# A change to a kernel

A Trainium2 kernel in Tile. Each change is traced through the code before it is run; then its result is given, and at the end why.

## The inputs

From the reference program:

~~~python
D_MODEL = 1024
BATCH = 1
SEQ = 1024
DEPTH = 1
ML_HEADS = 4
ML_DIM = 64
ML_WIDTH = ML_HEADS * ML_DIM
ML_CHUNK = 64
CONV_W = 4
DA_HEADS = 4
DA_QK_DIM = 32
DA_V_DIM = 2 * DA_QK_DIM
DA_WIDTH = DA_HEADS * DA_V_DIM
NSA_HEADS = 8
NSA_GROUPS = 2
NSA_REP = NSA_HEADS // NSA_GROUPS
NSA_DIM = 64
NSA_WIDTH = NSA_HEADS * NSA_DIM
NSA_KV = NSA_GROUPS * NSA_DIM
CMP_BLOCK = 32
CMP_STRIDE = 16
CMP_HIDDEN = 4 * NSA_DIM
SEL_BLOCK = 64
SEL_TOPK = 16
WINDOW = 512
Q_BLOCK = 128
D_MIX = ML_WIDTH + DA_WIDTH + NSA_WIDTH
D_FF = 4 * D_MODEL
EPS = 1e-6
FORCE_SCORE = 1e4
IN_SIZES = (ML_WIDTH, ML_WIDTH, ML_WIDTH, ML_WIDTH, ML_HEADS, ML_HEADS,
            2 * DA_HEADS * DA_QK_DIM, 2 * DA_HEADS * DA_QK_DIM, DA_WIDTH,
            NSA_WIDTH, NSA_KV, NSA_KV, NSA_KV, NSA_KV, NSA_KV, NSA_KV, 3 * NSA_HEADS)
IN_COLS = sum(IN_SIZES)
kernel_name = 'hybrid_mlstm_diffattn_nsa_block'
F32 = jnp.float32
_drawn_inputs = setup_inputs
def setup_inputs(seed: int = 0) -> dict:
    key = jax.random.key(seed)
    ks = jax.random.split(key, 18)
    def nrm(k, shape, scale):
        return jax.random.normal(k, shape, F32) * scale
    x = nrm(ks[0], (BATCH, SEQ, D_MODEL), 1.0)
    norm1 = 1.0 + nrm(ks[1], (DEPTH, D_MODEL), 0.02)
    w_in = nrm(ks[2], (DEPTH, D_MODEL, IN_COLS), D_MODEL ** -0.5)
    ml_conv = nrm(ks[3], (DEPTH, CONV_W, 2 * ML_WIDTH), CONV_W ** -0.5)
    ig_bias = nrm(ks[4], (DEPTH, ML_HEADS), 0.1)
    fg_bias = jnp.linspace(3.0, 6.0, ML_HEADS, dtype=F32)[None, :] + nrm(ks[5], (DEPTH, ML_HEADS), 0.01)
    ml_gate_bias = jnp.concatenate([ig_bias, fg_bias], axis=-1)
    ml_norm = 1.0 + nrm(ks[6], (DEPTH, ML_WIDTH), 0.02)
    da_lambda = nrm(ks[7], (DEPTH, 4, DA_QK_DIM), 0.1)
    da_norm = 1.0 + nrm(ks[8], (DEPTH, DA_WIDTH), 0.02)
    nsa_pe = nrm(ks[9], (DEPTH, 2, CMP_BLOCK, NSA_DIM), 0.1)
    nsa_w1 = nrm(ks[10], (DEPTH, 2, CMP_BLOCK * NSA_DIM, CMP_HIDDEN), (CMP_BLOCK * NSA_DIM) ** -0.5)
    nsa_w2 = nrm(ks[11], (DEPTH, 2, CMP_HIDDEN, NSA_DIM), CMP_HIDDEN ** -0.5)
    w_out = nrm(ks[12], (DEPTH, D_MIX, D_MODEL), D_MIX ** -0.5)
    norm2 = 1.0 + nrm(ks[13], (DEPTH, D_MODEL), 0.02)
    w_ff1 = nrm(ks[14], (DEPTH, D_MODEL, D_FF), D_MODEL ** -0.5)
    w_ff2 = nrm(ks[15], (DEPTH, D_FF, D_MODEL), D_FF ** -0.5)
    final_norm = 1.0 + nrm(ks[16], (D_MODEL,), 0.02)
    return {'x': x, 'norm1': norm1, 'w_in': w_in, 'ml_conv': ml_conv, 'ml_gate_bias': ml_gate_bias,
            'ml_norm': ml_norm, 'da_lambda': da_lambda, 'da_norm': da_norm, 'nsa_pe': nsa_pe,
            'nsa_w1': nsa_w1, 'nsa_w2': nsa_w2, 'w_out': w_out, 'norm2': norm2,
            'w_ff1': w_ff1, 'w_ff2': w_ff2, 'final_norm': final_norm}
def setup_inputs(seed=0):
    import zlib
    import numpy as np
    out = dict(_drawn_inputs(seed))
    spreads = {}
    factors = {'ml_norm': 83.631,
     'da_norm': 110.864,
     'nsa_pe': 38.638,
     'norm2': 12.252,
     'final_norm': 23.56,
     'nsa_w1': 3.465,
     'nsa_w2': 2.956}
    for name, (base, spread) in spreads.items():
        noise = np.random.default_rng([zlib.crc32(name.encode()), seed]).standard_normal(out[name].shape)
        drawn = base * np.exp(spread * noise) if base else spread * noise
        out[name] = jnp.asarray(drawn.astype(out[name].dtype))
    for name, factor in factors.items():
        out[name] = (out[name] * factor).astype(out[name].dtype)
    return out
~~~

## The kernel

This version passes the check below. Parts that the changes do not touch are left out, as marked.

~~~python
import math
from contextlib import ExitStack
import concourse.bass as bass
import concourse.tile as tile
from concourse import mybir
from concourse._compat import with_exitstack
F32 = mybir.dt.float32
F32R = mybir.dt.float32r
BF16 = mybir.dt.bfloat16
AF = mybir.ActivationFunctionType
ALU = mybir.AluOpType
AX = mybir.AxisListType
PSUM = bass.MemoryType.PSUM
P = 128
S = 1024
D = 1024
NT = S // P
KT = D // P
# ... lines 19 to 22 left out
C_MLQ, C_MLK, C_MLV, C_MLO, C_MLI = 0, 256, 512, 768, 1024
C_DAQ, C_DAK, C_DAV = 1032, 1288, 1544
C_NSQ, C_KC, C_VC, C_KS, C_VS, C_KW, C_VW, C_NSG = 1800, 2312, 2440, 2568, 2696, 2824, 2952, 3080
def f32(ap):
    return ap.bitcast(F32)
# ... lines 28 to 49 left out
):
# ... lines 51 to 54 left out
    w_out_r = w_out[0].rearrange("(kt p) c -> p kt c", p=P)
    w1_r = w_ff1[0].rearrange("(kt p) c -> p kt c", p=P)
    w2_r = w_ff2[0].rearrange("(kt p) c -> p kt c", p=P)
    def rows_bc(src, n, off=0):
        return bass.AP(tensor=src.tensor, offset=src.offset + off, ap=[[0, P], [1, n]])
# ... lines 60 to 78 stand in the diff
        total = [sum(c for c, _ in st) / w for st, w in streams]
        while True:
            live = [i for i, (st, _) in enumerate(streams) if pos[i] < len(st)]
            if not live:
                return
            i = min(live, key=lambda z: done[z] / max(total[z], 1e-9))
            c, fn = streams[i][0][pos[i]]
            pos[i] += 1
            done[i] += c
            fn()
    def merged(*streams):
        res = []
        def rec(c, fn):
            return c, (lambda: res.append((c, fn)))
        merge(*[([rec(c, fn) for c, fn in st], w) for st, w in streams])
        return res
    def bank2(name, shape=(P, 1024)):
        return sc.tile(list(shape), F32, tag="sc", name=name)
    def small(name, n, dt=F32, p=P, bufs=None):
        return sm.tile([p, n], dt, tag=name, name=name, bufs=bufs)
    def hi_lo(src, hi, lo, scale=1.0):
        nc.scalar.activation(hi, src, AF.Copy, scale=scale)
        if scale == 1.0:
            nc.vector.tensor_tensor(lo, src, f32(hi), op=ALU.subtract)
        else:
            nc.vector.scalar_tensor_tensor(lo, src, scale, f32(hi), op0=ALU.mult, op1=ALU.subtract)
    ident = const.tile([P, P], F32, name="ident")
# ... lines 106 to 108 left out
    identb = const.tile([P, P], BF16, name="identb")
# ... lines 110 to 118 left out
    def norm_pre(name, xt, g_bc, t):
        junk = unit(f"{name}_j{t}")
        ss = small("n_ss", 1)
        nc.scalar.activation(junk, xt, AF.Square, accum_out=ss)
        r = rstd_of("n", ss, 1, D)
        nc.vector.scalar_tensor_tensor(junk, xt, r[:, 0:1], g_bc, op0=ALU.mult, op1=ALU.mult)
# ... lines 125 to 137 stand in the diff
    hTl = T_tiles("hTl")
    g1 = unit("g1")
    xts = []
# ... lines 141 to 146 left out
    def T_mov(tiles, kt, h):
        return tiles[h][kt // 2][:, kt % 2, :]
    def T_stat(tiles, kt, t):
        tt = t % 4
# ... lines 151 to 158 left out
    mlv = mlstk.enter_context(tc.tile_pool(name="mlv", bufs=1, side="right"))
    vaug = mlv.tile([P, NT, 4, 65], F32, name="vaug", bufs=1)
# ... lines 161 to 163 left out
    with tc.tile_pool(name="wA", bufs=1, side="right") as wA:
# ... lines 165 to 169 left out
        def w_split(name, raw, n, g0=None):
            wh = wA.tile([P, KT, NA], F32R, tag="hi", name=f"{name}_hi", bufs=2)
            wl = wA.tile([P, KT, NA], F32R, tag="lo", name=f"{name}_lo", bufs=2)
            for q in range(2):
                k = slice(4 * q, 4 * q + 4)
                hi_lo(raw[:, k, 0:n], wh[:, k, 0:n], wl[:, k, 0:n])
            if g0 is not None:
                hi_lo(wg[:, :, g0:g0 + 8], wh[:, :, n:n + 8], wl[:, :, n:n + 8])
# ... lines 178 to 184 stand in the diff
                    nc.tensor.matmul(pt[:, :NA], T_stat(a, kt, t), b[:, kt, :], start=(i == 0), stop=(i == 23))
                    i += 1
            evac(t, pt)
# ... lines 188 to 204 left out
        xs = [norm_pre("n1", xts[0], g1, 0)]
# ... lines 206 to 214 left out
        for nm, c0, g0, ev in (("pB", C_MLV, 0, evB), ("pC", C_DAV, 8, evC)):
# ... lines 216 to 220 left out
        w = w_split("pD", raw, 256, 16)
        for t in range(NT):
            w_tok("pD", w, t, evD)
# ... lines 224 to 230 stand in the diff
            nc.sync.dma_start(raw, w_in_r[:, :, c0:c0 + P])
            wh = wT.tile([P, KT, P], F32R, tag="hi", name=f"{name}_hi", bufs=2)
            wl = wT.tile([P, KT, P], F32R, tag="lo", name=f"{name}_lo", bufs=2)
            hi_lo(raw, wh, wl)
# ... lines 235 to 241 stand in the diff
                    nc.tensor.matmul(pt, a[:, kt, :], T_mov(b, kt, h), start=(i == 0), stop=(i == 23))
                    i += 1
            evac(h, pt)
        return [(0.1, load), (5.2, lambda: half(0)), (5.2, lambda: half(1))]
    def run(tasks):
        for _, fn in tasks:
            fn()
    def ahead(groups):
        res = []
        for i, g in enumerate(groups):
            if i == 0:
                res.append(g[0])
            if i + 1 < len(groups):
                res.append(groups[i + 1][0])
            res.extend(g[1:])
        return res
# ... lines 258 to 262 left out
    def ml_conv_silu(j):
        zp = unit(f"zp{j}")
        def ev(h, pt):
            nc.scalar.copy(zp[:, 512 * h:512 * h + 512], pt)
            if h == 0:
                return
            cv = unit(f"mlqk{j}")
            nc.vector.tensor_scalar(cv, zp, cw[:, j, 3:4], None, op0=ALU.mult)
            for d in range(1, 4):
                nc.vector.scalar_tensor_tensor(cv[:, d:S], zp[:, 0:S - d], cw[:, j, 3 - d:4 - d], cv[:, d:S],
# ... lines 273 to 279 stand in the diff
        dbg("mlq0", mlq[0]); dbg("mlk1", mlk[1]); dbg("gif", gif.rearrange("p a b -> p (a b)")); dbg("gns", gns.rearrange("p a b -> p (a b)"))
        dbg("dav1", dav[1].rearrange("p a b -> p (a b)"))
    gmix = const.tile([P, 512], F32, name="gmix")
# ... lines 283 to 299 left out
    NR = NT * 4
    identr = mlp.tile([NR, NR], F32R, name="identr", bufs=1)
# ... lines 302 to 313 left out
    nc.vector.tensor_scalar(l_a, fpre, -1.0, None, op0=ALU.mult)
    nc.vector.tensor_tensor(l_a, l_a, fpre, op=ALU.min)
    nc.scalar.activation(l_a, l_a, AF.Exp)
# ... lines 317 to 330 stand in the diff
    nc.vector.tensor_copy(uT, pr[0:NR, P:2 * P])
    cmx = mrow("cmx")
    zrow = mrow("zrow")
    nc.vector.memset(zrow, 0.0)
    nc.vector.tensor_tensor_scan(cmx, zrow, uT, -3.0e38, ALU.add, ALU.max)
# ... lines 336 to 342 stand in the diff
    nc.vector.tensor_copy(g1r, p1[0:1, 0:2 * NR])
    mp = mrow("mp", NR, 1)
    nc.vector.memset(mp, 0.0)
    mrd = mrow("mrd", NR, 1, F32R)
# ... lines 347 to 353 left out
    cm = mrow("cm", dt=F32R)
    nc.vector.tensor_scalar(cm, cmx, mcol[:, 0:1], None, op0=ALU.max)
    cmf = f32(cm)
    nc.vector.tensor_scalar(mcol[:, 1:2], cmf[:, P - 1:P], -1.0, None, op0=ALU.mult)
    er = mrow("er")
    nc.scalar.activation(er, cmf, AF.Exp, bias=mcol[:, 0:1], scale=-1.0)
# ... lines 360 to 366 stand in the diff
    nc.vector.tensor_copy(cols.rearrange("p a c h -> p (a c h)"), pcol[:, 0:3 * NR])
    nc.vector.tensor_scalar(cols[:, 1], cols[:, 1], 0.125, None, op0=ALU.mult)
    nc.vector.tensor_scalar(msk, msk, er[:, P - 1:P], None, op0=ALU.mult)
    nc.tensor.matmul(pcol[:, 128:128 + 2 * NT], par.rearrange("p a m -> p (a m)"), msk, start=True, stop=True)
    slast = mlp.tile([P, NT, 2], F32, name="slast", bufs=1)
    nc.vector.tensor_copy(slast.rearrange("p c j -> p (c j)"), pcol[:, 128:128 + 2 * NT])
    cst = [None]
# ... lines 374 to 397 stand in the diff
            nc.vector.tensor_tensor(kw_, pk[:, 0:256].rearrange("p (h d) -> p h d", h=4),
                                    cols[:, 1, c, :, None].to_broadcast([P, 4, 64]), op=ALU.mult)
        ml_st[c] = Wt, kw_
# ... lines 401 to 436 stand in the diff
        den = small("mlden", 4)
        nc.vector.scalar_tensor_tensor(den, num[:, :, 64], -1.0, num[:, :, 64], op0=ALU.mult, op1=ALU.max)
        nc.vector.tensor_tensor(den, den, cols[:, 2, c, :], op=ALU.max)
# ... lines 440 to 446 left out
        nc.sync.dma_start(yml_d[c * P:(c + 1) * P, :], yv)
    ml_tasks = [(2.0, lambda: ml_a(0))]
    for c in range(NT):
# ... lines 450 to 474 stand in the diff
                raws[nm] = [unit(f"{nm}T{g}") for g in range(2)]
            for g in range(2):
                dst = raws[nm][g]
                r = slice(64 * g, 64 * g + 64)
                eng = nc.scalar.copy if g == 0 else nc.vector.tensor_copy
                eng(dst[0:64, 512 * h:512 * h + 512], pt[r, :])
                if h == 0:
                    eng(dst[64:128, 0:511], pt[r, 1:512])
                else:
                    eng(dst[64:128, 511:1023], pt[r, :])
        return proj_T(nm, c0, ev)
# ... lines 486 to 499 left out
    def compress(v, nm):
        st = {}
        w1v = nsa_w1[0, v].rearrange("(a p) f -> p a f", p=P)
        def part(a4):
# ... lines 504 to 513 left out
            for aa in range(4):
                a = 4 * a4 + aa
                blk = small("blk", 2 * NCB)
                for g in range(2):
                    src = raws[nm][g].rearrange("p (c s) -> p c s", s=16)
# ... lines 519 to 522 left out
        def fin():
# ... lines 524 to 539 left out
            po = bank(f"cmpo{nm}", tag="ot")
# ... lines 541 to 552 left out
            else:
                for g in range(2):
                    for m in range(2):
                        nc.tensor.matmul(po[0:NCB, g * 64:(g + 1) * 64],
                                         hid[:, m * 2 * NCB + g * NCB:m * 2 * NCB + (g + 1) * NCB],
                                         w2c[:, 1, m, :], start=(m == 0), stop=(m == 1))
                for r in range(2):
                    nc.vector.tensor_scalar(vcs[64 * r:64 * r + NCB, r].rearrange("p g d -> p (g d)"),
# ... lines 561 to 571 stand in the diff
    mlstk.close()
    mdiag = const.tile([P, P], BF16, name="mdiag")
    nc.gpsimd.memset(mdiag, 0.0)
    nc.gpsimd.affine_select(out=mdiag, in_=mdiag, compare_op=ALU.is_ge, fill=NEG, base=0,
# ... lines 576 to 587 left out
    wk = wstk.enter_context(tc.tile_pool(name="wk", bufs=2, side="right"))
    yda = [unit(f"yda{i}", (P, 4, 256)) for i in range(2)]
    nlam = const.tile([P, 1], F32, name="nlam")
    def da_lam():
# ... lines 592 to 596 left out
        nc.vector.tensor_tensor(lp, l4[:, 0:4:2, :], l4[:, 1:4:2, :], op=ALU.mult)
        lam_s = small("lam_s", 2, bufs=1)
        nc.vector.tensor_reduce(lam_s, lp, axis=AX.X, op=ALU.add)
        nc.scalar.activation(lam_s, lam_s, AF.Exp)
        nc.vector.tensor_tensor(nlam, lam_s[:, 1:2], lam_s[:, 0:1], op=ALU.subtract)
# ... lines 602 to 628 stand in the diff
        qs = slice(qt * P, (qt + 1) * P)
# ... lines 630 to 650 stand in the diff
        nc.vector.reciprocal(cf, dens[:, 1:2])
        nc.vector.scalar_tensor_tensor(cf, cf, dens[:, 0:1], nlam, op0=ALU.mult, op1=ALU.mult)
        nc.vector.scalar_tensor_tensor(ps_[0][:, :kl], ps_[1][:, :kl], cf[:, 0:1], ps_[0][:, :kl],
                                       op0=ALU.mult, op1=ALU.add)
        st["att"].append(ps_[0])
# ... lines 656 to 662 stand in the diff
            for k in range(n):
                nc.tensor.transpose(pt[:, k * P:(k + 1) * P], st["att"][hh][:, (k0 + k) * P:(k0 + k + 1) * P], ident)
            a_ = wk.tile([P, 512], F32, tag="dPT", name=f"daPT{j}_{qt}_{k0}_{hh}", bufs=3)
            nc.scalar.copy(a_[:, :n * P], pt[:, :n * P])
            aT.append(a_)
        for k in range(n):
            kt = k0 + k
            for hh in range(2):
                h = 2 * j + hh
                nc.tensor.matmul(st["po"][64 * hh:64 * hh + 64, 0:P], dav[kt // 4][:, kt % 4, h * 64:(h + 1) * 64],
                                 aT[hh][:, k * P:(k + 1) * P], start=(kt == 0), stop=(kt == qt))
    def da_fin(j, qt, st):
        po = st["po"]
# ... lines 676 to 686 left out
    for j in range(2):
        for qt in range(NT):
            st = {}
            sc_t = [(0.12 * (qt + 1) + 0.2, lambda j=j, qt=qt, hh=hh, st=st: da_score(j, qt, hh, st)) for hh in range(2)]
            if j == 1 and qt == 0:
                sc_t.insert(0, (0.1, lambda: da_stack(1)))
            da_tasks += sc_t if prev is None else merged((sc_t, 1.0), (prev, 1.0))
# ... lines 694 to 734 stand in the diff
    def ns_cmp(qt):
        st = ns_st[qt]
        gt = gns[:, qt, :].rearrange("p (h b) -> p h b", b=3)
        sps = bank(f"nsc{qt}")
# ... lines 739 to 741 left out
            nc.tensor.matmul(o, st["QS"][:, h, :], kcs_h[:, g, :], start=True, stop=False)
            nc.tensor.matmul(o, st["QS"][:, h, :], kcs_l[:, g, :], start=False, stop=False)
# ... lines 744 to 749 left out
        for h in range(8):
            nc.scalar.activation(pc[:, h, :], sps[:, h * 64:(h + 1) * 64], AF.Exp, bias=nmc[:, h:h + 1],
                                 accum_out=dn[:, h:h + 1])
# ... lines 753 to 756 left out
        pt = bank(f"nscT{qt}")
# ... lines 758 to 761 left out
        py = bank(f"nscy{qt}")
# ... lines 763 to 769 left out
    def ns_max(qt):
        st = ns_st[qt]
        tasks = []
        for bi, br in enumerate(("s", "w")):
            k0, nk = ns_range(br, qt)
            kl = nk * P
            for pi, off in enumerate(range(0, kl, 512)):
                w = min(512, kl - off)
# ... lines 778 to 784 stand in the diff
                        if br == "w" and qt >= 4 and off == 0:
                            seq.append((identb, mtail, o, o + P))
                        if off + w == kl:
                            seq.append((identb, mdiag, o + w - P, o + w))
                        for z, (a, b, c0, c1) in enumerate(seq):
                            nc.tensor.matmul(mx_[:, c0:c1], a, b, start=(z == 0), stop=(z == len(seq) - 1))
                    n = len(hs)
                    dst = (st["nm"] if pi == 0 else st["nm2"])[:, 8 * bi + h0:8 * bi + h0 + n]
# ... lines 793 to 799 left out
        def rows():
            pt = bank(f"nsr{qt}")
            nc.tensor.transpose(pt[0:16, 0:P], st["nm"], ident)
# ... lines 803 to 808 left out
    def ns_attn(qt):
        st = ns_st[qt]
        units = [(bi, br, k) for bi, br in enumerate(("s", "w")) for k in range(ns_range(br, qt)[1])]
        tasks = []
# ... lines 813 to 825 stand in the diff
                                        pattern=[[0, 8], [1, P]], channel_multiplier=-1)
            if br == "w" and qt >= 4 and k == 0:
                nc.gpsimd.affine_select(out=pv, in_=pv, compare_op=ALU.is_gt, fill=0.0, base=0,
                                        pattern=[[0, 8], [-1, P]], channel_multiplier=1)
            st["p", br, k] = pT
        def pv_(bi, br, k):
            k0, nk = ns_range(br, qt)
            kt = k0 + k
# ... lines 834 to 840 stand in the diff
            if nk == 1:
# ... lines 842 to 851 stand in the diff
                st["oT", br] = oT
        for i, u in enumerate(units):
            tasks.append((0.9, lambda u=u: score(*u)))
            if i > 0:
                tasks.append((0.9, lambda u=units[i - 1]: pv_(*u)))
        tasks.append((0.9, lambda u=units[-1]: pv_(*u)))
        return tasks
    def ns_fin(qt):
        st = ns_st[qt]
        gt = gns[:, qt, :].rearrange("p (g r b) -> p g r b", g=2, b=3)
        pd = bank(f"nsd{qt}")
        for i, (br, g) in enumerate((b, g) for b in ("s", "w") for g in range(2)):
            nc.tensor.matmul(pd[32 * i:32 * i + 32, :], ones32, st["acc", br][:, g, :], start=True, stop=True)
        dsb = wk.tile([P, 4, P], F32, tag="tmp", name=f"dsb{qt}", bufs=2)
        nc.scalar.copy(dsb.rearrange("p r q -> p (r q)"), pd)
        pt = bank(f"nsdT{qt}", (P, 4, P))
        for r in range(4):
            nc.tensor.transpose(pt[:, r, :], dsb[:, r, :], ident)
        cf = st["cf"][:, 0:16].rearrange("p (b g r) -> p b g r", b=2, g=2)
        nc.vector.reciprocal(cf, pt.rearrange("p r (b g z) -> p b g r z", b=2, g=2)[:, :, :, :, 0])
        for bi in range(2):
            nc.vector.tensor_tensor(cf[:, bi], cf[:, bi], gt[:, :, :, 1 + bi], op=ALU.mult)
        y = ynsu[qt // 2][:, qt % 2, :]
        for bi, br in enumerate(("s", "w")):
            pt = bank(f"nsy{br}{qt}", (P, 4, P))
            for r in range(4):
                nc.tensor.transpose(pt[:, r, :], st["oT", br][:, r, :], ident)
            tmp = wk.tile([P, 2, 4, 64], F32, tag="tmp", name=f"ytmp{br}{qt}", bufs=2)
            nc.vector.tensor_tensor(tmp, pt.rearrange("p r (g d) -> p g r d", g=2),
                                    cf[:, bi, :, :, None].to_broadcast([P, 2, 4, 64]), op=ALU.mult)
# ... lines 882 to 888 stand in the diff
        if qt > 0:
            cur.insert(min(6, len(cur)), (3.0, lambda qt=qt: ns_fin(qt - 1)))
        ns_tasks += merged((cur, 1.0), (ns_max(qt + 1), 1.0)) if qt + 1 < NT else cur
    ns_tasks.append((3.0, lambda: ns_fin(NT - 1)))
    merge((ns_tasks, 1.0), (da_tasks, 1.0))
    mTh, mTl = [], []
    yml = [unit(f"ymlb{i}", (P, 4, 256)) for i in range(2)]
    for i in range(2):
        nc.sync.dma_start(yml[i], yml_d[i * 512:(i + 1) * 512, :].rearrange("(t p) c -> p t c", p=P))
    for qt in range(NT):
        hi = unit(f"mTh{qt}", (P, KT, P), F32R)
        lo = unit(f"mTl{qt}", (P, KT, P), F32R)
        for q in range(2):
            pt = bank(f"mT{qt}_{q}", (P, 4, P))
            for k in range(4):
                if q == 0:
                    src = (yml if k < 2 else yda)[qt // 4][:, qt % 4, (k % 2) * P:(k % 2 + 1) * P]
                else:
                    src = ynsu[qt // 2][:, qt % 2, k * P:(k + 1) * P]
                nc.tensor.transpose(pt[:, k, :], src, ident)
            hi_lo(pt, hi[:, 4 * q:4 * q + 4, :], lo[:, 4 * q:4 * q + 4, :])
# ... lines 910 to 915 left out
    with tc.tile_pool(name="wo", bufs=1, side="right") as wop:
        woh, wol = [], []
        for kt in range(KT):
# ... lines 919 to 927 left out
        for t in range(NT):
            nc.sync.dma_start(x2[t], x[t * P:(t + 1) * P, :])
# ... lines 930 to 936 stand in the diff
                        nc.tensor.matmul(pt, a[t][:, kt, :], b[kt][:, ns_], start=(i == 0), stop=(i == 23))
                        i += 1
                nc.vector.tensor_tensor(x2[t][:, ns_], x2[t][:, ns_], pt, op=ALU.add)
# ... lines 940 to 945 left out
            xs = norm_pre("n2", x2[t], g2, t)
# ... lines 947 to 950 left out
    def ff_load(c):
        fs = slice(c * FC, (c + 1) * FC)
        r1 = [ffp.tile([P, 4, FC], F32, tag="raw", name=f"f1r{c}_{i}", bufs=4) for i in range(2)]
        res = []
# ... lines 955 to 961 left out
    def ff_load2(c):
        res = []
        for i in range(2):
# ... lines 965 to 969 left out
            res.append((a, b))
        return res
    def ff1(c, w):
        res = []
# ... lines 974 to 991 stand in the diff
            res.append((ah, al))
        return res
    def ff2(c, act, w):
        for t in range(NT):
# ... lines 996 to 1002 stand in the diff
                        nc.tensor.matmul(pt, act[k][a][:, ts_], w[k][b][:, ns_], start=(i == 0), stop=(i == 5))
                        i += 1
                nc.vector.tensor_tensor(x2[t][:, ns_], x2[t][:, ns_], pt, op=ALU.add)
# ... lines 1006 to 1029 left out
def kernel(**inputs):
# ... lines 1031 to 1037 left out
    for name in _INS:
        a = _np.ascontiguousarray(inputs[name])
        arrays[f"in_{name}_dram"] = a
        args.append(nc.dram_tensor(f"in_{name}_dram", a.shape, _mybir.dt.from_np(a.dtype), kind="ExternalInput").ap())
    for i, (shape, dtype) in enumerate(_OUTS):
        dt = _mybir.dt.from_np(_np.dtype(dtype))
        args.append(nc.dram_tensor(f"out_{i}_dram", shape, dt, kind="ExternalOutput").ap())
# ... lines 1045 to 1048 left out
~~~

## The check

Each version is built for the chip and then run in the instruction-level simulator with its race detector on. The run must end, and the outputs must be finite and agree with the reference within bounds. A version can fail by a data race, a semaphore race, a deadlock, NaN or inf, wrong values, a read of memory that it has not written, or a refusal by the build. The simulator fills memory that was never written with NaN and refuses most reads of bytes that still belong to an earlier tile. Tile gives a tile its slot at its first write; tiles of one tag take their slots in the order in which the code first writes them, while other ready work may be reordered; a deadlock over slots is found when the kernel is built. The race detector takes semaphore waits and drains, with what follows from them, as order. Queue order serves between TensorE's matmuls and transposes, except in the row-tile case below; on another engine it does not order a compute instruction's write after an earlier compute instruction's read, whatever the distance. It also counts as data races, when nothing orders them, two engines on one PSUM bank and 32-partition quadrant, reads included; two matmuls from different row tiles of one tiling mode into one bank and quadrant; and two Pool instructions in which different Q7 cores both read or both write the same 16 partitions, the cores being counted from each operand's start partition. A wait on an engine's compute instruction covers its earlier compute instructions. Most reads of SBUF or PSUM bytes last written under another tensor's name are refused, padding included.

## Change 1, to the kernel above

~~~diff
--- before.py
+++ after.py
@@ -60,19 +60,36 @@
     const = ctx.enter_context(tc.tile_pool(name="const", bufs=1))
     sm = ctx.enter_context(tc.tile_pool(name="sm", bufs=3))
     up = ctx.enter_context(tc.tile_pool(name="up", bufs=33))
-    mm = ctx.enter_context(tc.tile_pool(name="mm", bufs=4, space=PSUM))
-    sc = ctx.enter_context(tc.tile_pool(name="sc", bufs=2, space=PSUM))
+    mm = ctx.enter_context(tc.tile_pool(name="mm", bufs=6, space=PSUM))
     dr = ctx.enter_context(tc.tile_pool(name="dr", bufs=1, space=bass.MemoryType.DRAM))
     yml_d = dr.tile([S, 256], F32, name="yml_d")
-    da1_d = dr.tile([2, P, S], F32, name="da1_d")
+    da_d = dr.tile([2, 2, 2, P, S], F32, name="da_d")
+    nq_d = dr.tile([2, 4, P, S], F32, name="nq_d")
     def unit(name, shape=(P, 1024), dt=F32):
         return up.tile(list(shape), dt, tag="u", name=name)
-    def bank(name, shape=(P, 512), tag="mm"):
-        return mm.tile(list(shape), F32, tag=tag, name=name, bufs=2 if tag == "mm" else 1)
-    turn = [0]
-    def bank_any(name):
-        turn[0] = (turn[0] + 1) % 4
-        return bank(name, tag=("mm", "mx", "mm", "ot")[turn[0]])
+    def bank(name, shape=(P, 512), tag="b"):
+        return mm.tile(list(shape), F32, tag=tag, name=name, bufs=6 if tag == "b" else 1)
+    def merge(*streams):
+        done = [0.0] * len(streams)
+        pos = [0] * len(streams)
+        total = [sum(c for c, _ in st) / w for st, w in streams]
+        while True:
+            live = [i for i, (st, _) in enumerate(streams) if pos[i] < len(st)]
+            if not live:
+                return
+            i = min(live, key=lambda z: done[z] / max(total[z], 1e-9))
+            c, fn = streams[i][0][pos[i]]
+            pos[i] += 1
+            done[i] += c
+            fn()
+    def merged(*streams):
+        res = []
+        def rec(c, fn):
+            return c, (lambda: res.append((c, fn)))
+        merge(*[([rec(c, fn) for c, fn in st], w) for st, w in streams])
+        return res
+    def bank(name, shape=(P, 512), tag="b"):
+        return mm.tile(list(shape), F32, tag=tag, name=name, bufs=6 if tag == "b" else 1)
     def merge(*streams):
         done = [0.0] * len(streams)
         pos = [0] * len(streams)
@@ -125,13 +142,15 @@
         return junk
     def norm_post(name, xs, dst_hi, dst_lo, t):
         h, tt = t // 4, t % 4
-        pt = bank2(f"{name}_pt{t}", (P, KT, P))
-        for kt in range(KT):
-            nc.tensor.transpose(pt[:, kt, :], xs[:, kt * P:(kt + 1) * P], ident)
-        for q in range(4):
-            hi = dst_hi[h][q][:, :, tt * P:(tt + 1) * P]
-            lo = dst_lo[h][q][:, :, tt * P:(tt + 1) * P]
-            hi_lo(pt[:, 2 * q:2 * q + 2, :], hi, lo)
+        for z in range(2):
+            pt = bank(f"{name}_pt{t}_{z}", (P, 4, P))
+            for k in range(4):
+                kt = 4 * z + k
+                nc.tensor.transpose(pt[:, k, :], xs[:, kt * P:(kt + 1) * P], ident)
+            for u in range(2):
+                hi = dst_hi[h][2 * z + u][:, :, tt * P:(tt + 1) * P]
+                lo = dst_lo[h][2 * z + u][:, :, tt * P:(tt + 1) * P]
+                hi_lo(pt[:, 2 * u:2 * u + 2, :], hi, lo)
     def T_tiles(name):
         return [[unit(f"{name}{h}_{q}", (P, 2, 512), F32R) for q in range(4)] for h in range(2)]
     hTh = T_tiles("hTh")
@@ -178,7 +197,7 @@
             return wh, wl
         def w_tok(name, w, t, evac):
             wh, wl = w
-            pt = bank_any(f"{name}_p{t}")
+            pt = bank(f"{name}_p{t}")
             i = 0
             for kt in range(KT):
                 for a, b in ((hTh, wh), (hTl, wh), (hTh, wl)):
@@ -224,7 +243,7 @@
     nc.scalar.activation(gns, gns, AF.Sigmoid)
     mlp = mlstk.enter_context(tc.tile_pool(name="mlp", bufs=2, side="right"))
     wT = mlstk.enter_context(tc.tile_pool(name="wT", bufs=2, side="right"))
-    def proj_T(name, c0, evac, any_bank=False):
+    def proj_T(name, c0, evac):
         st = {}
         def load():
             raw = wT.tile([P, KT, P], F32, tag="raw", name=f"{name}_raw", bufs=2)
@@ -235,7 +254,7 @@
             st["w"] = wh, wl
         def half(h):
             wh, wl = st["w"]
-            pt = bank_any(f"{name}_p{h}") if any_bank else bank(f"{name}_p{h}")
+            pt = bank(f"{name}_p{h}")
             i = 0
             for kt in range(KT):
                 for a, b in ((wh, hTh), (wl, hTh), (wh, hTl)):
@@ -273,7 +292,7 @@
                                                op0=ALU.mult, op1=ALU.add)
             nc.scalar.activation(cv, cv, AF.Silu)
             mlqk.append(cv)
-        return proj_T(f"pml{j}", C_MLQ + P * j, ev, True)
+        return proj_T(f"pml{j}", C_MLQ + P * j, ev)
     run(ahead([ml_conv_silu(j) for j in range(4)]))
     mlq, mlk = mlqk[:2], mlqk[2:]
     if dbg:
@@ -317,14 +336,14 @@
     nc.scalar.activation(l_a, l_a, AF.Ln, bias=1.0)
     nc.vector.tensor_scalar(logf, fpre, 0.0, None, op0=ALU.min)
     nc.vector.tensor_tensor(logf, logf, l_a, op=ALU.subtract)
-    pb_ = bank("mlb", tag="ot")
+    pb_ = bank("mlb")
     nc.tensor.matmul(pb_[:, 0:NR], tri, logf.rearrange("p c h -> p (c h)"), start=True, stop=True)
     bu = mlp.tile([P, 2, NT, 4], F32, name="bu", bufs=1)
     nc.vector.tensor_copy(bu[:, 0].rearrange("p c h -> p (c h)"), pb_[:, 0:NR])
     nc.vector.tensor_tensor(bu[:, 1], ipre, bu[:, 0], op=ALU.subtract)
     u_t = bu[:, 1]
     bT, uT = mrow("bT"), mrow("uT")
-    pr = bank("mlr", tag="mx")
+    pr = bank("mlr")
     nc.tensor.transpose(pr[0:NR, 0:P], bu[:, 0].rearrange("p c h -> p (c h)"), ident)
     nc.tensor.transpose(pr[0:NR, P:2 * P], bu[:, 1].rearrange("p c h -> p (c h)"), ident)
     nc.vector.tensor_copy(bT, pr[0:NR, 0:P])
@@ -336,7 +355,7 @@
     gl = mrow("gl", 2)
     nc.vector.tensor_copy(gl[:, 0:1], bT[:, P - 1:P])
     nc.vector.tensor_copy(gl[:, 1:2], cmx[:, P - 1:P])
-    p1 = bank("mlp1", tag="ot")
+    p1 = bank("mlp1")
     nc.tensor.transpose(p1[0:1, 0:NR], gl[:, 0:1], ident[0:NR, 0:NR])
     nc.tensor.transpose(p1[0:1, NR:2 * NR], gl[:, 1:2], ident[0:NR, 0:NR])
     g1r = mrow("g1r", 2 * NR, 1)
@@ -360,7 +379,7 @@
     nc.scalar.activation(uT, uT, AF.Exp, bias=mcol[:, 1:2])
     nc.vector.tensor_tensor(bT, bT, cmf, op=ALU.add)
     nc.scalar.activation(bT, bT, AF.Exp, scale=-1.0)
-    pcol = bank("mlcol", tag="mx")
+    pcol = bank("mlcol")
     for i, rows in enumerate((er, uT, bT)):
         nc.tensor.transpose(pcol[:, i * NR:(i + 1) * NR], rows, ident[0:NR, 0:NR])
     cols = mlp.tile([P, 3, NT, 4], F32, name="cols", bufs=1)
@@ -374,24 +393,25 @@
     ml_st = {}
     def ml_a(c):
         ck = slice(c * P, (c + 1) * P)
-        pa = bank2(f"mla{c}", (P, 2, 4, P))
+        pa = [bank(f"mla{c}_{a}", (P, 4, P)) for a in range(2)]
         for h in range(4):
-            nc.tensor.matmul(pa[:, h % 2, 2 + h // 2, :], identr[:, 4 * c + h:4 * c + h + 1].to_broadcast([NR, P]), cm,
+            nc.tensor.matmul(pa[h % 2][:, 2 + h // 2, :], identr[:, 4 * c + h:4 * c + h + 1].to_broadcast([NR, P]), cm,
                              start=True, stop=True)
         for h in range(4):
             r = slice(64 * (h % 2), 64 * (h % 2) + 64)
-            nc.tensor.matmul(pa[:, h % 2, h // 2, :], mlk[h // 2][r, ck], mlq[h // 2][r, ck], start=True, stop=True)
+            nc.tensor.matmul(pa[h % 2][:, h // 2, :], mlk[h // 2][r, ck], mlq[h // 2][r, ck], start=True, stop=True)
         Et = mlp.tile([P, 2, 2, P], F32, tag="E", name=f"E{c}", bufs=2)
         for h in range(4):
-            nc.scalar.activation(Et[:, h % 2, h // 2, :], pa[:, h % 2, 2 + h // 2, :], AF.Exp,
+            nc.scalar.activation(Et[:, h % 2, h // 2, :], pa[h % 2][:, 2 + h // 2, :], AF.Exp,
                                  bias=u_t[:, c, h:h + 1], scale=-1.0)
         nc.gpsimd.affine_select(out=Et, in_=Et, compare_op=ALU.is_ge, fill=0.0, base=0,
                                 pattern=[[0, 2], [0, 2], [1, P]], channel_multiplier=-1)
         Wt = mlp.tile([P, 2, 2, P], F32, tag="W", name=f"W{c}", bufs=2)
-        nc.vector.scalar_tensor_tensor(Wt, pa[:, :, 0:2, :], 0.125, Et, op0=ALU.mult, op1=ALU.mult)
+        for a in range(2):
+            nc.vector.scalar_tensor_tensor(Wt[:, a], pa[a][:, 0:2, :], 0.125, Et[:, a], op0=ALU.mult, op1=ALU.mult)
         kw_ = None
         if c < NT - 1:
-            pk = bank(f"mlkt{c}", tag="mx")
+            pk = bank(f"mlkt{c}")
             for j in range(2):
                 nc.tensor.transpose(pk[:, j * P:(j + 1) * P], mlk[j][:, ck], ident)
             kw_ = mlp.tile([P, 4, 64], F32, tag="kw", name=f"kw{c}", bufs=2)
@@ -401,36 +421,35 @@
     def ml_b(c):
         ck = slice(c * P, (c + 1) * P)
         Wt, kw_ = ml_st.pop(c)
-        pn = bank2(f"mln{c}")
+        pn = [bank(f"mln{c}_{a}") for a in range(2)]
         if c < NT - 1:
             for h in range(4):
                 r0 = 64 * (h % 2)
-                o = 512 + 65 * (h // 2)
-                nc.tensor.matmul(pn[r0:r0 + 64, o:o + 65], kw_[:, h, :], vaug[:, c, h, :], start=True, stop=True)
+                o = 65 * (h // 2)
+                nc.tensor.matmul(pn[1][r0:r0 + 64, o:o + 65], kw_[:, h, :], vaug[:, c, h, :], start=True, stop=True)
         for h in range(4):
-            nc.tensor.matmul(pn[:, h * 65:(h + 1) * 65], Wt[:, h % 2, h // 2, :], vaug[:, c, h, :], start=True, stop=True)
+            nc.tensor.matmul(pn[0][:, h * 65:(h + 1) * 65], Wt[:, h % 2, h // 2, :], vaug[:, c, h, :], start=True, stop=True)
         if c > 0:
             for h in range(4):
                 r = slice(64 * (h % 2), 64 * (h % 2) + 64)
-                o = 512 * (h % 2) + 260 + 65 * (h // 2)
-                nc.tensor.matmul(pn[:, o:o + 65], mlq[h // 2][r, ck], cst[0][r, h // 2, :], start=True, stop=True)
+                o = 260 + 65 * (h // 2)
+                nc.tensor.matmul(pn[h % 2][:, o:o + 65], mlq[h // 2][r, ck], cst[0][r, h // 2, :], start=True, stop=True)
         if c < NT - 1:
             Cn = mlp.tile([P, 2, 65], F32, tag="C", name=f"C{c}", bufs=2)
             for j in range(2):
-                o = 512 + 65 * j
+                o = 65 * j
                 if c == 0:
-                    nc.vector.tensor_copy(Cn[:, j, :], pn[:, o:o + 65])
+                    nc.vector.tensor_copy(Cn[:, j, :], pn[1][:, o:o + 65])
                 else:
-                    nc.vector.scalar_tensor_tensor(Cn[:, j, :], cst[0][:, j, :], slast[:, c, j:j + 1], pn[:, o:o + 65],
+                    nc.vector.scalar_tensor_tensor(Cn[:, j, :], cst[0][:, j, :], slast[:, c, j:j + 1], pn[1][:, o:o + 65],
                                                    op0=ALU.mult, op1=ALU.add)
             cst[0] = Cn
         num = mlp.tile([P, 4, 65], F32, tag="num", name=f"num{c}", bufs=2)
-        intra = pn[:, 0:260].rearrange("p (h d) -> p h d", h=4)
+        intra = pn[0][:, 0:260].rearrange("p (h d) -> p h d", h=4)
         if c > 0:
-            inter = pn.rearrange("p (a x) -> p a x", a=2)[:, :, 260:390].rearrange("p a (j d) -> p a j d", j=2)
-            e_in = cols[:, 0, c, :].rearrange("p (j a) -> p a j", a=2)[:, :, :, None]
-            nc.vector.tensor_tensor(num.rearrange("p (j a) d -> p a j d", a=2), inter,
-                                    e_in.to_broadcast([P, 2, 2, 65]), op=ALU.mult)
+            for a in range(2):
+                nc.vector.tensor_tensor(num[:, a:4:2, :], pn[a][:, 260:390].rearrange("p (j d) -> p j d", j=2),
+                                        cols[:, 0, c, a:4:2, None].to_broadcast([P, 2, 65]), op=ALU.mult)
             nc.vector.tensor_tensor(num, num, intra, op=ALU.add)
         else:
             nc.vector.tensor_copy(num, intra)
@@ -450,25 +469,35 @@
         if c + 1 < NT:
             ml_tasks.append((2.0, lambda c=c: ml_a(c + 1)))
         ml_tasks.append((2.2, lambda c=c: ml_b(c)))
-    def proj_raw(nm, c0):
+    def proj_staged(nm, c0, dst, scale):
         d = {}
         def ev(h, pt):
             if h == 0:
-                d["u"] = raws[nm] = unit(nm)
-            nc.scalar.copy(d["u"][:, 512 * h:512 * h + 512], pt)
-            if h == 1 and nm in ("daq1", "dak1"):
-                nc.sync.dma_start(da1_d[("daq1", "dak1").index(nm)], d["u"])
+                d["h"], d["l"] = unit(nm + "_sh", dt=F32R), unit(nm + "_sl", dt=F32R)
+            hs = slice(512 * h, 512 * h + 512)
+            hi_lo(pt, d["h"][:, hs], d["l"][:, hs], scale)
+            if h == 1:
+                nc.sync.dma_start(dst(0), f32(d["h"]))
+                nc.sync.dma_start(dst(1), f32(d["l"]))
         return proj_T(nm, c0, ev)
+    KH, KL = {}, {}
+    def proj_keys(br, c0):
+        bi = "sw".index(br)
+        def ev(h, pt):
+            if h == 0:
+                for g in range(2):
+                    KH[br, g] = unit(f"KH{br}{g}", dt=F32R)
+                    KL[br, g] = unit(f"KL{br}{g}", dt=F32R)
+                    nc.gpsimd.tensor_copy(KL[br, g][64:96, :], ident[64:96, 64 + bi:65 + bi].to_broadcast([32, S]))
+            hs = slice(512 * h, 512 * h + 512)
+            for g in range(2):
+                r = slice(64 * g, 64 * g + 64)
+                o = slice(64 - 64 * g, 128 - 64 * g)
+                nc.scalar.copy(KH[br, g][r, hs], pt[r, :])
+                nc.scalar.copy(KH[br, g][o, hs], pt[r, :])
+                nc.vector.tensor_tensor(KL[br, g][0:64, hs], pt[r, :], f32(KH[br, g][r, hs]), op=ALU.subtract)
+        return proj_T("k" + br, c0, ev)
     raws = {}
-    nsqr = []
-    def proj_nsq(j):
-        def ev(h, pt):
-            if j == 0:
-                nsqr.extend(unit(f"nsq{2 * h + i}", (P, 2, 4, P)) for i in range(2))
-            for i in range(2):
-                nc.scalar.activation(nsqr[2 * h + i][:, :, j, :],
-                                     pt[:, 256 * i:256 * i + 256].rearrange("p (t q) -> p t q", t=2), AF.Copy, scale=0.125)
-        return proj_T(f"pnsq{j}", C_NSQ + P * j, ev)
     def proj_cmp(nm, c0):
         def ev(h, pt):
             if h == 0:
@@ -561,11 +590,14 @@
                                             po[0:NCB, 0:P], 0.5, None, op0=ALU.mult)
         return [(1.8, lambda a4=a4: part(a4)) for a4 in range(4)] + [(0.5, fin)]
     cmp_setup()
-    tk = ahead([proj_cmp("kc", C_KC), proj_cmp("vc", C_VC), proj_raw("daq0", C_DAQ), proj_raw("dak0", C_DAK),
-                proj_raw("ks", C_KS), proj_raw("kw", C_KW), proj_raw("daq1", C_DAQ + P), proj_raw("dak1", C_DAK + P)]
-               + [proj_nsq(j) for j in range(4)])
-    tk = tk[:7] + merged((tk[7:13], 1.0), (compress(0, "kc") + compress(1, "vc"), 1.0)) + tk[13:]
-    merge((tk, 1.0), (ml_tasks, 1.25))
+    groups = [proj_cmp("kc", C_KC), proj_cmp("vc", C_VC)]
+    groups += [proj_staged(f"da{n}{j}", c0 + P * j, lambda z, n=n, j=j: da_d["qk".index(n), j, z],
+                           32.0 ** -0.5 if n == "q" else 1.0) for j in range(2) for n, c0 in (("q", C_DAQ), ("k", C_DAK))]
+    groups += [proj_staged(f"nq{j}", C_NSQ + P * j, lambda z, j=j: nq_d[z, j], 0.125) for j in range(4)]
+    groups += [proj_keys("s", C_KS), proj_keys("w", C_KW)]
+    tk = ahead(groups)
+    tk = tk[:7] + merged((tk[7:16], 1.0), (compress(0, "kc") + compress(1, "vc"), 1.0)) + tk[16:]
+    merge((tk, 1.0), (ml_tasks, 1.2))
     if dbg:
         for i in range(2):
             dbg(f"yml{i}", yml[i].rearrange("p a b -> p (a b)"))
@@ -602,27 +634,12 @@
         nc.vector.tensor_scalar(nlam, nlam, -LAM_INIT, None, op0=ALU.add)
     dqk = {}
     def da_stack(j):
-        qh = unit(f"dqh{j}", dt=F32R)
-        ql = unit(f"dql{j}", dt=F32R)
-        kh = unit(f"dkh{j}", dt=F32R)
-        kl = unit(f"dkl{j}", dt=F32R)
-        if j == 0:
-            q_, k_ = raws["daq0"], raws["dak0"]
-        else:
-            q_, k_ = unit("daq1b"), unit("dak1b")
-            nc.sync.dma_start(q_, da1_d[0])
-            nc.sync.dma_start(k_, da1_d[1])
-        nc.vector.tensor_scalar(q_, q_, 32.0 ** -0.5, None, op0=ALU.mult)
-        hi_lo(q_, qh, ql)
-        hi_lo(k_, kh, kl)
         for jj in range(4):
             Q = unit(f"dQ{j}{jj}", dt=F32R)
             K = unit(f"dK{j}{jj}", dt=F32R)
-            r = slice(32 * jj, 32 * jj + 32)
-            for i in range(4):
-                d = slice(32 * i, 32 * i + 32)
-                nc.sync.dma_start(f32(Q[d, :]), f32((qh if i % 2 == 0 else ql)[r, :]))
-                nc.sync.dma_start(f32(K[d, :]), f32((kh if i < 2 else kl)[r, :]))
+            for T, n, blocks in ((Q, 0, [[0, 2], [P * S, 2]]), (K, 1, [[P * S, 2], [0, 2]])):
+                src = da_d[n, j, 0, 32 * jj:32 * jj + 32, :]
+                nc.sync.dma_start(f32(T), bass.AP(tensor=src.tensor, offset=src.offset, ap=blocks + [[S, 32], [1, S]]))
             dqk[4 * j + jj] = Q, K
     def da_score(j, qt, hh, st):
         kl = P * (qt + 1)
@@ -630,21 +647,30 @@
         if hh == 0:
             st["rden"] = small("da_rden", 2, bufs=4)
             st["att"] = []
-        dens = small("da_den", 2, bufs=4)
+        dens = small("da_den", 4, bufs=4)
         ps_ = []
         for m in range(2):
             mp_ = 4 * j + 2 * hh + m
             Q, K = dqk[mp_]
-            s_ = bank2(f"das{mp_}_{qt}")
-            for n0 in range(0, kl, 512):
+            nm = small("da_nm", 2, bufs=8)
+            s_ = []
+            for z, n0 in enumerate(range(0, kl, 512)):
                 n1 = min(n0 + 512, kl)
-                nc.tensor.matmul(s_[:, n0:n1], Q[:, qs], K[:, n0:n1], start=True, stop=(n1 < kl))
-            nc.tensor.matmul(s_[:, kl - P:kl], identb, mdiag, start=False, stop=True)
-            nm = small("da_nm", 1, bufs=8)
-            nc.vector.tensor_reduce(nm, s_[:, :kl], axis=AX.X, op=ALU.max, negate=True)
+                b = bank(f"das{mp_}_{qt}_{z}")
+                nc.tensor.matmul(b[:, 0:n1 - n0], Q[:, qs], K[:, n0:n1], start=True, stop=(n1 < kl))
+                if n1 == kl:
+                    nc.tensor.matmul(b[:, n1 - n0 - P:n1 - n0], identb, mdiag, start=False, stop=True)
+                nc.vector.tensor_reduce(nm[:, z:z + 1], b[:, 0:n1 - n0], axis=AX.X, op=ALU.max, negate=True)
+                s_.append((b, n0, n1))
+            if len(s_) == 2:
+                nc.vector.tensor_tensor(nm[:, 0:1], nm[:, 0:1], nm[:, 1:2], op=ALU.min)
             p_ = wk.tile([P, S], F32, tag="dP", name=f"dap{mp_}_{qt}", bufs=5)
-            nc.scalar.activation(p_[:, :kl], s_[:, :kl], AF.Exp, bias=nm[:, 0:1], accum_out=dens[:, m:m + 1])
+            for z, (b, n0, n1) in enumerate(s_):
+                nc.scalar.activation(p_[:, n0:n1], b[:, 0:n1 - n0], AF.Exp, bias=nm[:, 0:1],
+                                     accum_out=dens[:, 2 * z + m:2 * z + m + 1])
             ps_.append(p_)
+        if kl > 512:
+            nc.vector.tensor_tensor(dens[:, 0:2], dens[:, 0:2], dens[:, 2:4], op=ALU.add)
         rden = st["rden"]
         nc.vector.reciprocal(rden[:, hh:hh + 1], dens[:, 0:1])
         cf = small("da_cf", 1, bufs=4)
@@ -656,7 +682,7 @@
     def da_pv(j, qt, k0, st):
         n = min(4, qt + 1 - k0)
         if k0 == 0:
-            st["po"] = bank(f"dao{j}_{qt}", tag="mm")
+            st["po"] = bank(f"dao{j}_{qt}", tag="po")
         aT = []
         for hh in range(2):
             pt = bank(f"daT{j}_{qt}_{k0}_{hh}")
@@ -694,41 +720,19 @@
             prev = [(0.44 * min(4, qt + 1 - k0), lambda j=j, qt=qt, k0=k0, st=st: da_pv(j, qt, k0, st))
                     for k0 in range(0, qt + 1, 4)] + [(0.1, lambda j=j, qt=qt, st=st: da_fin(j, qt, st))]
     da_tasks += prev
-    KH, KL = {}, {}
-    def ns_keys():
-        for bi, br in enumerate(("s", "w")):
-            src = raws["k" + br]
-            H = unit(f"nkh{br}", dt=F32R)
-            L = unit(f"nkl{br}", dt=F32R)
-            hi_lo(src, H, L)
-            for g in range(2):
-                kh = unit(f"KH{br}{g}", dt=F32R)
-                kl_ = unit(f"KL{br}{g}", dt=F32R)
-                r = slice(64 * g, 64 * g + 64)
-                nc.sync.dma_start(f32(kh[0:64, :]), f32(H[r, :]))
-                nc.sync.dma_start(f32(kh[64:128, :]), f32(H[r, :]))
-                nc.sync.dma_start(f32(kl_[0:64, :]), f32(L[r, :]))
-                nc.vector.tensor_copy(kl_[64:96, :], ident[64:96, 64 + bi:65 + bi].to_broadcast([32, S]))
-                KH[br, g], KL[br, g] = kh, kl_
     ynsu = []
     ns_st = [dict() for _ in range(NT)]
     def ns_q(qt):
         st = ns_st[qt]
         if qt % 2 == 0:
             ynsu.append(unit(f"yns{qt // 2}", (P, 2, 512)))
-        src = nsqr[qt // 2][:, qt % 2]
-        H = wk.tile([P, 4, P], F32R, tag="qh", name=f"nqh{qt}", bufs=1)
-        L = wk.tile([P, 4, P], F32R, tag="ql", name=f"nql{qt}", bufs=1)
-        hi_lo(src, H, L)
-        QS = unit(f"QS{qt}", (P, 4, 2, P), F32R)
-        M2 = unit(f"M2{qt}", (P, 4, 2, P), F32R)
-        for r in range(2):
-            rr = slice(64 * r, 64 * r + 64)
-            nc.sync.dma_start(f32(QS[0:64, :, r, :]), f32(H[rr]))
-            nc.sync.dma_start(f32(QS[64:128, :, r, :]), f32(L[rr]))
-            nc.sync.dma_start(f32(M2[0:64, :, r, :]), f32(H[rr]))
-        st["QS"] = QS.rearrange("p j r q -> p (j r) q")
-        st["M2"] = M2.rearrange("p j r q -> p (j r) q")
+        QS = unit(f"QS{qt}", (P, 8, P), F32R)
+        M2 = unit(f"M2{qt}", (P, 8, P), F32R)
+        src = nq_d[0, 0, :, qt * P:(qt + 1) * P]
+        hq = [[64 * S, 8], [1, P]]
+        nc.sync.dma_start(f32(QS), bass.AP(tensor=src.tensor, offset=src.offset, ap=[[4 * P * S, 2], [S, 64]] + hq))
+        nc.sync.dma_start(f32(M2[0:64]), bass.AP(tensor=src.tensor, offset=src.offset, ap=[[S, 64]] + hq))
+        st["QS"], st["M2"] = QS, M2
         st["nm"] = small("ns_nm", 16, bufs=2)
         st["nm2"] = small("ns_nm2", 16, bufs=2)
         st["cf"] = small("ns_cf", 24, bufs=3)
@@ -778,7 +782,7 @@
                 nb = 512 // w
                 def piece(h0, bi=bi, br=br, pi=pi, off=off, w=w, nb=nb, k0=k0, kl=kl):
                     hs = range(h0, min(8, h0 + nb))
-                    mx_ = bank(f"nsm{br}{qt}_{off}_{h0}", tag="mx")
+                    mx_ = bank(f"nsm{br}{qt}_{off}_{h0}")
                     for i, h in enumerate(hs):
                         o = i * w
                         seq = [(st["QS"][:, h, :], KH[br, h // 4][:, k0 * P + off:k0 * P + off + w], o, o + w)]
@@ -813,13 +817,13 @@
         def score(bi, br, k):
             k0, nk = ns_range(br, qt)
             ks = slice((k0 + k) * P, (k0 + k + 1) * P)
-            s_ = bank2(f"nst{br}{qt}_{k}", (P, 2, 512))
+            pT = wk.tile([P, 2, 512], F32, tag="PT", name=f"nsp{br}{qt}_{k}", bufs=3)
             for g in range(2):
                 gs = slice(4 * g, 4 * g + 4)
-                nc.tensor.matmul(s_[:, g, :], KH[br, g][:, ks], st["QS"][:, gs, :], start=True, stop=False)
-                nc.tensor.matmul(s_[:, g, :], KL[br, g][0:66, ks], st["M2"][0:66, gs, :], start=False, stop=True)
-            pT = wk.tile([P, 2, 512], F32, tag="PT", name=f"nsp{br}{qt}_{k}", bufs=3)
-            nc.scalar.activation(pT, s_, AF.Exp)
+                s_ = bank(f"nst{br}{qt}_{k}_{g}")
+                nc.tensor.matmul(s_, KL[br, g][0:66, ks], st["M2"][0:66, gs, :], start=True, stop=False)
+                nc.tensor.matmul(s_, KH[br, g][:, ks], st["QS"][:, gs, :], start=False, stop=True)
+                nc.scalar.activation(pT[:, g, :], s_, AF.Exp)
             pv = pT.rearrange("p g (r q) -> p (g r) q", r=4)
             if k == nk - 1:
                 nc.gpsimd.affine_select(out=pv, in_=pv, compare_op=ALU.is_ge, fill=0.0, base=0,
@@ -834,7 +838,7 @@
             pT = st["p", br, k]
             if k == 0:
                 st["o", br] = bank(f"nso{br}{qt}", tag="ot")
-            for g in range(2):
+            for g in (1, 0):
                 c0 = P * bi + 64 * g
                 nc.tensor.matmul(st["o", br][64 * g:64 * g + 64, :], vsw[kt // 4][:, kt % 4, c0:c0 + 64], pT[:, g, :],
                                  start=(k == 0), stop=(k == nk - 1))
@@ -842,10 +846,13 @@
                 st["acc", br] = pT
             elif k == 1:
                 acc = wk.tile([P, 2, 512], F32, tag="acc", name=f"acc{br}{qt}", bufs=2)
-                nc.gpsimd.tensor_tensor(acc, st["p", br, 0], pT, op=ALU.add)
+                nc.gpsimd.tensor_tensor(acc[:, 0], st["p", br, 0][:, 0], pT[:, 0], op=ALU.add)
+                nc.vector.tensor_tensor(acc[:, 1], st["p", br, 0][:, 1], pT[:, 1], op=ALU.add)
                 st["acc", br] = acc
             elif k > 1:
-                nc.gpsimd.tensor_tensor(st["acc", br], st["acc", br], pT, op=ALU.add)
+                acc = st["acc", br]
+                nc.gpsimd.tensor_tensor(acc[:, 0], acc[:, 0], pT[:, 0], op=ALU.add)
+                nc.vector.tensor_tensor(acc[:, 1], acc[:, 1], pT[:, 1], op=ALU.add)
             if k == nk - 1:
                 oT = wk.tile([P, 4, P], F32, tag="nsoT", name=f"nsoT{br}{qt}", bufs=2)
                 nc.scalar.copy(oT.rearrange("p r q -> p (r q)"), st["o", br])
@@ -882,7 +889,6 @@
             nc.gpsimd.tensor_tensor(y, y, tmp.rearrange("p g r d -> p (g r d)"), op=ALU.add)
         if dbg and qt in (0, 5, 7):
             dbg(f"yns{qt}", y)
-    ns_keys()
     ns_tasks = ns_max(0)
     for qt in range(NT):
         cur = ns_attn(qt)
@@ -930,7 +936,7 @@
         for t in range(NT):
             for n in range(2):
                 ns_ = slice(512 * n, 512 * n + 512)
-                pt = bank_any(f"wo{n}{t}")
+                pt = bank(f"wo{n}{t}")
                 i = 0
                 for kt in range(KT):
                     for a, b in ((mTh, woh), (mTl, woh), (mTh, wol)):
@@ -974,18 +980,17 @@
         for m in range(2):
             ah = unit(f"ah{c}_{m}", dt=F32R)
             al = unit(f"al{c}_{m}", dt=F32R)
-            pt = bank2(f"ff1_{c}_{m}")
             for h in range(2):
+                pt = bank(f"ff1_{c}_{m}_{h}")
                 i = 0
                 for kt in range(KT):
                     wh, wl = (w[kt // 4][z][:, kt % 4, m * P:(m + 1) * P] for z in range(2))
                     for a, b in ((wh, h2h), (wl, h2h), (wh, h2l)):
-                        nc.tensor.matmul(pt[:, 512 * h:512 * h + 512], a, T_mov(b, kt, h), start=(i == 0), stop=(i == 23))
+                        nc.tensor.matmul(pt, a, T_mov(b, kt, h), start=(i == 0), stop=(i == 23))
                         i += 1
-            for h in range(2):
                 hs = slice(512 * h, 512 * h + 512)
                 r_ = ffp.tile([P, 512], F32, tag="fr", name=f"fr{c}{m}{h}", bufs=3)
-                nc.scalar.activation(r_, pt[:, hs], AF.Relu)
+                nc.scalar.activation(r_, pt, AF.Relu)
                 nc.scalar.activation(ah[:, hs], r_, AF.Square)
                 nc.vector.tensor_tensor(r_, r_, r_, op=ALU.mult)
                 nc.vector.tensor_tensor(al[:, hs], r_, f32(ah[:, hs]), op=ALU.subtract)
@@ -996,7 +1001,7 @@
             ts_ = slice(t * P, (t + 1) * P)
             for n in range(2):
                 ns_ = slice(512 * n, 512 * n + 512)
-                pt = bank_any(f"ff2_{c}_{t}_{n}")
+                pt = bank(f"ff2_{c}_{t}_{n}")
                 i = 0
                 for k in range(2):
                     for a, b in ((0, 0), (1, 0), (0, 1)):
~~~

### Trace

1. The diff by hunk.
   - Pools: `mm` goes to 6 slots of tag `b`, `sc` goes, and DRAM tiles `da_d` and `nq_d` replace `da1_d`. `bank_any` goes; `merge`, `merged` and `bank` are repeated.
   - `norm_post`: two one-bank tiles replace one of two banks.
   - `w_tok`, `proj_T`, gate scalars: tags only.
   - `ml_a` and `ml_b`: `pa` and `pn` become lists of two banks.
   - `proj_staged` sends hi and lo to DRAM; `proj_keys` builds KH and KL with a Pool copy into partitions 64 to 95.
   - Task list: 12 groups, new slice bounds.
   - `da_stack` loads Q and K through hand-built DRAM patterns; `da_score` works per bank, with wider `da_nm` and `da_den`; `da_pv` uses tag `po`.
   - `ns_keys` goes; `ns_q` loads from `nq_d`.
   - `ns_max` tag; `score` per bank, KL first; `pv_` with g order (1, 0) and `acc` split between Pool and Vector.
   - `wo`, `ff1`, `ff2`: one-bank tiles.

2. PSUM count. Tag `b` has 6 banks, `po` 1, `ot` 1: 8 of 8. The printed users of `bank2` are all rewritten. A call in a left-out line cannot be judged. Does any task hold more than 6? `ml_a` needs 2 plus `pk`; `ml_b` needs 2; `da_score` needs at most 2 per m. The long accumulations `po` and `ot` stand outside the rotation, so no slot cycle shows.

3. `norm_post`, t=5: h=1, tt=1; z=1, u=1 takes `pt[:, 2:4]`, kt 6 and 7, into tile q=3. This is the old mapping.

4. `ml_a`: scores for heads 0 and 2 use row tile 0 and go to `pa[0]`; heads 1 and 3 use row tile 64 and go to `pa[1]`. The row tiles stay in separate banks. `Wt[:, a]` is [P,2,P], as are `pa[a][:, 0:2, :]` and `Et[:, a]`.

5. `ml_b`, c=3: state products lie in `pn[1]` columns 0 to 129, inter terms in both banks at 260 to 389, intra in `pn[0]` columns 0 to 259. Nothing overlaps, and every product is a single start=True matmul, so cleared written-bits hurt no partial sum. Inter for h=1 goes to `pn[1]`, and `num[:, 1:4:2]` takes heads 1 and 3. At c=7 `pn[1]` holds inter alone; at c=0 no inter is read.

6. Staging of DA. `da_d[n, j, z]` has z stride P*S. Q uses blocks `[[0, 2], [P * S, 2]]`, so block i reads z = i%2; K swaps them, so z = i//2. These equal the old `i % 2` and `i < 2`. The q scale enters both parts through `hi_lo(..., scale)`. Every row is written by the two stores before the load. Is the order kept with a hand-built AP? It names `src.tensor`, the tile's own tensor; the builder's tracking beyond that is not printed. The DRAM side has four dims against two on chip with equal element counts and order; nothing printed refuses that.

7. Staging of NSA queries. `nq_d` has z stride 4*P*S, and head h = 2j+r starts at row 64h, which `[64 * S, 8]` walks. QS rows 0 to 63 get hi and rows 64 to 127 get lo. M2 gets hi in rows 0 to 63; rows 64 and 65 come from `rows`, whose store is left out.

8. Task slice. `ahead` gives 36 tasks; the first seven are load 0, load 1, halves of kc, load 2, halves of vc. Both raws are complete before `compress` at index 7. Then `tk[7:16]` and `tk[16:]` lose nothing.

9. Unit slots. At the end of the projections hTh and hTl take 16, mlqk 4, KH and KL 8; with `dav` and `vsw`, if they are units, at least 32 of 33. Staged pairs leave after their stores, which wait for nothing later. In attention, DA stacks 8, keys 8, those four, `yda` 2, `ynsu` 4 and QS/M2 about 4 to 6 stay below 33. No deadlock follows.

10. `da_score`. kl=128: one bank, `nm[:, 0:1]`, dens columns 0 and 1. kl=640: pieces 512 and 128; the mask falls on columns 0 to 127 of the second. `nm` takes the min of two negated maxima; dens columns 2 and 3 are written for both m before the add. At kl=512, `n1 == kl` on the first piece and `kl > 512` is false. All read columns are written.

11. `proj_keys` values. For g=1, `KH[64:128]` and `KH[0:64]` both take pt rows 64 to 127, and KL rows 0 to 63 take the difference; the Vector inputs both start at 64. KL row 64+bi is one, and the matmul reads rows 0 to 65. Bytes are complete, since the copy spans all S columns.

12. The engine of that copy: `nc.gpsimd.tensor_copy(KL[br, g][64:96, :], ident[64:96, ...])`. SBUF operands are legal. The check counts Q7 cores from each operand's start partition: here partitions 64 to 79 fall to core 0 and 80 to 95 to core 1. Neighbours on Pool are `affine_select(out=Et, in_=Et, ...)` during the interleave with `ml_tasks`, and later `nc.gpsimd.memset(mdiag, 0.0)`. Both start at partition 0, so cores 4 and 5 handle 64 to 95. The copy and an Et select both read and both write those groups with different cores.

13. Does a wait separate them? An Et select waits for Scalar's exponentials, and those depend on PE, `u_t` and the Et slot, none of which depends on the KL copy. KL is first consumed by score matmuls in the next phase. `mdiag` is a fresh const tile with no input, so its memset carries no data wait. The Trainium skill's GPSIMD Engine Reference says that consecutive Pool instructions are no barrier between the Q7 cores; a completion wait is needed. The removed form ran on Vector, where no such core split exists. These tiles are distinct, and no printed line gives the order. An incidental wait through slot reuse could cover one side.

14. The rest. `acc` halves on Pool and Vector are disjoint bytes, all operands starting at partition 0. `score` begins its group with KL start=True and ends with KH; the reversed g order in `pv_` writes separate column tiles. `ff1` reads each bank after its 24th matmul.

15. Ranking. The arithmetic closes. The open question is the Pool copy from partition 64 beside Pool work from partition 0, with no wait found between them; by the check's wording that is a data race if nothing orders them. What remains uncertain is whether incidental waits cover it and whether the detector wants shared bytes as well. The forecast is a data race, with a pass the main alternative.

Verdict before the run: it fails with a data race (chance of passing: 42 in 100).

### Result

The version deadlocked.

~~~text
DeadlockException: Deadlock detected!
Tile nsps1_1_3586 (needed by I-3590, InstActivation from kernel.py::826) is waiting for a slot of tag 'PT' of pool 'wk' (bufs=3); all of that tag's slots are held by nsps0_0_3323, nsps1_0_3553, nspw0_0_3396.
Tile nsmw2_0_7_3713 (needed by I-3714, InstMatmult from kernel.py::794) is waiting for a slot of tag 'b' of pool 'mm' (bufs=6); all of that tag's slots are held by nsts1_1_0_3587, nsts1_1_1_3591, nstw1_0_0_3664, nstw1_0_1_3668, nstw1_1_0_3704, nstw1_1_1_3708.
If the tiles on a line above must be live at the same time, raise bufs= for their tag or give some of them another tag.
  line 1050, in kernel: with _tile.TileContext(nc) as tc:
~~~

## Why change 1 failed

Another version passed the same check. Against the failing version (the hunks that bear on the fault; 12 others are left out):

~~~diff
--- before.py
+++ after.py
@@ -68,7 +68,11 @@
     def unit(name, shape=(P, 1024), dt=F32):
         return up.tile(list(shape), dt, tag="u", name=name)
     def bank(name, shape=(P, 512), tag="b"):
-        return mm.tile(list(shape), F32, tag=tag, name=name, bufs=6 if tag == "b" else 1)
+        return mm.tile(list(shape), F32, tag=tag, name=name, bufs=3 if tag in ("b", "st") else 1)
+    turn = [0]
+    def bank_any(name, shape=(P, 512)):
+        turn[0] ^= 1
+        return bank(name, shape, ("b", "st")[turn[0]])
     def merge(*streams):
         done = [0.0] * len(streams)
         pos = [0] * len(streams)
@@ -820,7 +804,7 @@
             pT = wk.tile([P, 2, 512], F32, tag="PT", name=f"nsp{br}{qt}_{k}", bufs=3)
             for g in range(2):
                 gs = slice(4 * g, 4 * g + 4)
-                s_ = bank(f"nst{br}{qt}_{k}_{g}")
+                s_ = bank(f"nst{br}{qt}_{k}_{g}", tag="st")
                 nc.tensor.matmul(s_, KL[br, g][0:66, ks], st["M2"][0:66, gs, :], start=True, stop=False)
                 nc.tensor.matmul(s_, KH[br, g][:, ks], st["QS"][:, gs, :], start=False, stop=True)
                 nc.scalar.activation(pT[:, g, :], s_, AF.Exp)
@@ -893,7 +877,7 @@
     for qt in range(NT):
         cur = ns_attn(qt)
         if qt > 0:
-            cur.insert(min(6, len(cur)), (3.0, lambda qt=qt: ns_fin(qt - 1)))
+            cur.insert(min(6, len(cur)) if qt > 1 else 0, (3.0, lambda qt=qt: ns_fin(qt - 1)))
         ns_tasks += merged((cur, 1.0), (ns_max(qt + 1), 1.0)) if qt + 1 < NT else cur
     ns_tasks.append((3.0, lambda: ns_fin(NT - 1)))
     merge((ns_tasks, 1.0), (da_tasks, 1.0))
~~~

At qt = 0 each branch has one key tile, so `st["acc", br] = pT` keeps `nsps0_0` and `nspw0_0` alive until `ns_fin(0)` reads them. `nsps1_0` lives until the k == 1 addition, which needs `nsps1_1`. That fills the three `PT` slots.

`cur.insert(min(6, len(cur)), ...)` puts `ns_fin(0)` behind all four scores of qt = 1. The last three write their six banks (`nsts1_1`, `nstw1_0`, `nstw1_1`, two each), but the exponentials that would free them wait for `PT`. All six `b` slots are then held. `nsmw2_0_7` waits for one, and `nsd0` of `ns_fin(0)`, also tag `b`, comes later in the code. So `PT` waits for `ns_fin(0)` and `ns_fin(0)` for `b`.

The deciding rule, that tiles of one tag are first written in code order, is the check's; the message names the holders.

In the passing kernel scores used `sc` while `ns_fin` used `mm` and the maxima `mx`, so blocked scores could not starve it. The repair gives scores tag `st` and places `ns_fin(0)` first for qt = 1, which frees both old `PT` tiles before the new scores. Both remove dependencies, so it is a cure. Whether either alone suffices is not run.

On a chip. The build stops while the instructions are being ordered, so no program exists and nothing reaches a chip.

The trace in hindsight. Step 2 went wrong: "`po` and `ot` stand outside the rotation, so no slot cycle shows". It counted banks within one task and assumed each bank is freed promptly, without asking what its exponential needs. Step 9 looked for deadlock only among unit slots. `PT` with `bufs=3`, the `nk == 1` alias and the insertion at 6 are all printed; listing qt = 1 as s0, s1, pv, w0, pv, w1, `ns_fin(0)` gives three blocked scores times two banks, exactly six. Step 14 passed over the new `score` tag.

Steps 12, 13 and 15 built the forecast on the Pool copy from partition 64. They noted that incidental waits might cover it, then ranked it first. No printed hunk of the passing version touches that copy, though 12 hunks are left out. The run of the failing version stopped at the build, before the race detector. Whether the copy races, and whether waits order it, is not shown by that run.

To carry over. When separate PSUM tags are merged into one, follow which tiles that tag's holders wait for in other pools, across tasks. Ask whether the task that frees those tiles itself needs a later slot of the merged tag.
